# Hybrid retention and attention layers, then mixed attention and expert mixture

A Trainium2 kernel in raw Bass, and a series of changes to it. Each change is traced through the code, then its result is given.

Two layers, each a `Fori` trip, run gated retention, sink attention, mixing and a feed-forward block on 272 tokens; a second stage on 256 tokens then runs two kinds of attention, layer norms, routing and sixteen experts. Weights arrive in groups of four slots in `raw`; ACT copies each slot to `w_hi`, DVE forms the remainder `w_lo`, and PE sums three products per block into `lin[0]` or `lin[1]`. ACT and DVE also evaluate the nonlinear parts, with PE results passing through `ps`. Every engine has its own program, and semaphores such as `chunk_done`, `split_ready` and `acc_free` order slots, accumulators and activations by running counts. Within one engine, drains or semaphore waits separate a write from the next read of the same bytes.

## The inputs

The reference program's inputs, by name, type and shape:

~~~text
x: float32 [1, 256, 1024]
meta_tokens: float32 [16, 1024]
w_in: float32 [2, 1024, 5888]
w_ret_o: float32 [2, 1024, 1024]
w_att_o: float32 [2, 512, 1024]
w_mix_o: float32 [2, 1024, 1024]
w_ff1: float32 [2, 1024, 4096]
w_ff2: float32 [2, 4096, 1024]
norm_mix_pre: float32 [2, 1024]
norm_mix_post: float32 [2, 1024]
norm_ff_pre: float32 [2, 1024]
norm_ff_post: float32 [2, 1024]
ret_decay: float32 [2, 2, 8]
attn_sink: float32 [2, 8]
w_in_2: float32 [1, 1024, 3072]
g_sb_2: float32 [1, 512]
g_dil_2: float32 [1, 512]
w_out_2: float32 [1, 1024, 1024]
ln1_g_2: float32 [1, 1024]
ln1_b_2: float32 [1, 1024]
ln2_g_2: float32 [1, 1024]
ln2_b_2: float32 [1, 1024]
rel_bias_2: float32 [32, 8]
w_router_2: float32 [1024, 16]
b_router_2: float32 [16]
w_gate_2: float32 [1, 16, 1024, 1024]
w_up_2: float32 [1, 16, 1024, 1024]
w_down_2: float32 [1, 16, 1024, 1024]
~~~

## The kernel

This version passes the check below. Parts that the changes do not touch are left out, as marked.

~~~python
from contextlib import ExitStack
import concourse.bass as bass
from concourse import mybir
F32 = mybir.dt.float32
F32R = mybir.dt.float32r
ALU = mybir.AluOpType
ACT = mybir.ActivationFunctionType
AX = mybir.AxisListType
D = 1024
SEQ = 256
META = 16
TOK = SEQ + META
LAYERS = 2
KT = D // 128
PAIRS = 4
D_FF = 4 * D
FF_HALVES = 2
FF_BLOCKS = D_FF // 128 // FF_HALVES
EXPERTS = 16
TILES = [(0, 128), (128, 128), (256, TOK - 256)]
SPAN = 2 * TOK
ALPHA = 2.0 ** 0.25
RMS_EPS, HEAD_EPS, LN_EPS = 1e-6, 1e-6, 1e-5
NEG = -1e30
SLOTS = 4
G_GATE, G_SIG, G_RET, G_ATT = 0, 2, 6, 10
G_RETO, G_ATTO, G_MIX, G_FF = 12, 14, 15, 17
G_HALF = 8
G_LAYER = 33
G_QKV = LAYERS * G_LAYER
G_OUT = G_QKV + 6
G_EXP = G_OUT + 2
G_END = G_EXP + 6 * EXPERTS
GROUPS = G_END + 1
A_GATE, A_SIG, A_RET, A_ATT, A_RETO, A_ATTO, A_MIX, A_FF = 0, 4, 12, 20, 23, 27, 31, 35
A_HALF = 12
A_LAYER = 59
A_QKV = LAYERS * A_LAYER
A_OUT = A_QKV + 12
A_EXP = A_OUT + 4
C_GAIN, C_DECAY, C_SINK, C_LAYER = 0, 32, 48, 56
C_LN, C_GHEAD, C_BROUTER, C_SECOND = 0, 32, 40, 56
LN_SETS = 6
def load_exp_ln(nc, act):
    act.add_instruction(mybir.InstLoadActFuncSet(
        name=nc.get_next_instruction_name(), engine=mybir.EngineType.Activation,
        act_func_set_id=LN_SETS, ins=[], outs=[]))
def build_program(nc, weights, h_in, layer_par, second_par, rope, toeplitz, att_mask, squares,
                  stick, bias_map, bias_add, rel_bias, w_router, tie_order, out):
    with ExitStack() as ctx:
        def sb(name, shape, dt=F32):
            return ctx.enter_context(nc.sbuf_tensor(name, shape, dt))
        def sem(name):
            return ctx.enter_context(nc.semaphore(name))
# ... lines 55 to 92 left out
        def two_tiles(t):
            axes = "p a n -> p (a n)"
            return t[:, :, :].rearrange(axes)[:, 0:2 * 384].rearrange("p (j n) -> p j n", j=2)
# ... lines 96 to 106 left out
        bias_dram = nc.dram_tensor("bias_dram", (8, 512), F32).ap()
        PERM_R, PERM_A, CENTER, IDENT, ONES_D, ONES_HEAD, ONES_HALF, AFTER, ALL_ONES, FLIP = range(10)
        lin = [ctx.enter_context(nc.psum_tensor(f"lin{i}", [128, 512], F32)) for i in range(2)]
        ps = [ctx.enter_context(nc.psum_tensor(f"ps{i}", [128, 512], F32)) for i in range(6)]
# ... lines 111 to 155 left out
        N_CONST = 12
        block = ctx.enter_context(nc.Block())
        def at(t, i, n=TOK, p=slice(0, 128)):
            if type(i) is int:
                return t[p, i, 0:n]
            return t[p, bass.ds(i, 1), 0:n].rearrange("p a n -> p (a n)")
        def col(t, i):
            return t[:, bass.ds(i, 1)] if type(i) is not int else t[:, i:i + 1]
        @block.sync
# ... lines 165 to 179 left out
        def _(pool):
            pool.wait_ge(brow_s, 1)
            pool.dma_start(bias_dram, brow[:, :]).then_inc(bias_stored, 16)
            pool.wait_ge(bias_stored, 16)
            pool.wait_ge(mix_ready, LAYERS)
            for first, start, n in ((0, 128, 128), (128, 0, 256)):
                src = bass.AP(bias_dram.tensor, start, [[1, 128], [512, 8], [1, n]])
                pool.dma_start(head_bias[:, :, first:first + n], src).then_inc(bias_s, 16)
        @block.tensor
        def _(pe):
            def chunk_mm(g, s, bank, rhs, kts, n, first=True, last=True, lhs_k=0, done=True):
                hi, lo = rhs
                steps = len(kts)
                for i, k in enumerate(kts):
                    pe.matmul(lin[bank][:, 0:n], w_lo[:, s, lhs_k + i, :], hi[:, k, 0:n],
                              start=first and i == 0, stop=False)
                    pe.matmul(lin[bank][:, 0:n], w_hi[:, s, lhs_k + i, :], lo[:, k, 0:n],
                              start=False, stop=False)
                    mm = pe.matmul(lin[bank][:, 0:n], w_hi[:, s, lhs_k + i, :], hi[:, k, 0:n],
                                   start=False, stop=last and i == steps - 1)
                if done:
                    mm.then_inc(chunk_done, 1)
                return mm
            def chunk(g, s, bank, a, rhs, kts, n, first=True, last=True):
                pe.wait_ge(split_ready, g * SLOTS + (s + 1 + SLOTS))
                if first:
                    pe.wait_ge(acc_free[bank], a + 1)
                chunk_mm(g, s, bank, rhs, kts, n, first, last)
            def group(g, a, rhs, n):
                for s in range(SLOTS):
                    chunk(g, s, s % 2, a + s // 2, rhs, range(KT), n)
            def norm(w):
                pe.wait_ge(norm_sum, w + 1)
                pe.matmul(ps[0][:, 0:TOK], sq[:, ONES_D, :], row_sum[:, 0:TOK], start=True, stop=True)\
                    .then_inc(norm_bc, 1)
            X = (x_hi, x_lo)
            FF = (f_hi, f_lo)
            pe.sem_inc(chunk_done, SLOTS)
            pe.wait_ge(consts, 16 * N_CONST)
            pe.matmul(ps[5][0:8, :], relb[:, :], bmap[:, :], start=True, stop=True).then_inc(bmm_s, 1)
            with pe.Fori(0, LAYERS) as l:
                G = l * G_LAYER
                A = l * A_LAYER
                norm(l * 4)
                with pe.Fori(0, 2) as i:
                    pe.wait_ge(u_lo, l * 2 + 1)
                    group(G + G_GATE + i, A + A_GATE + i * 2, X, TOK)
                with pe.Fori(0, 4) as i:
                    group(G + G_SIG + i, A + A_SIG + i * 2, X, TOK)
                with pe.Fori(0, PAIRS) as i:
                    u = l * PAIRS + i
                    group(G + G_RET + i, A + A_RET + i * 2, X, TOK)
                    for j in range(2):
                        pe.wait_ge(ret_raw, u * 4 + j + 1)
                        pe.matmul(ps[j][:, 0:TOK], sq[:, PERM_R, :], raw_qk[:, j, :],
# ... lines 235 to 257 left out
                    for j in range(2):
                        pe.wait_ge(squared, u * 2 + j + 1)
                        pe.matmul(ps[bank[j][1]][:, 0:TOK], sq[:, ONES_HEAD, :], head_sq[:, j, :],
                                  start=True, stop=True).then_inc(var_done, 1)
                for s in range(SLOTS):
                    chunk(G + G_ATT, s, s % 2, A + A_ATT + s // 2, X, range(KT), TOK)
                for s in range(2):
                    chunk(G + G_ATT + 1, s, s % 2, A + A_ATT + 2, X, range(KT), TOK)
                for s in range(2, SLOTS):
                    pe.drain()
                    pe.wait_ge(split_ready, (G + G_ATT + 1) * SLOTS + (s + 1 + SLOTS))
                    pe.sem_inc(chunk_done, 1)
                pe.wait_ge(a_raw, l * 2 + 1)
                pe.matmul(ps[0][:, 0:TOK], sq[:, PERM_A, :], raw_qk[:, 1, :], start=True, stop=True)\
                    .then_inc(a_perm, 1)
                pe.wait_ge(a_raw, l * 2 + 2)
                for t, (t0, tn) in enumerate(TILES):
                    mm = pe.matmul(ps[2][0:tn, t * 128:(t + 1) * 128], raw_v[:, 0, t0:t0 + tn],
                                   sq[:, IDENT, :], start=True, stop=True)
                mm.then_inc(a_vt, 1)
                with pe.Fori(0, PAIRS) as i:
                    u = l * PAIRS + i
                    pe.wait_ge(a_rot, l + 1)
                    pe.wait_ge(a_v, l + 1)
                    pe.wait_ge(a_stage, u + 1)
                    pe.matmul(ps[0][:, 0:TOK], sq[:, PERM_A, :], raw_qk[:, 0, :], start=True, stop=True)\
                        .then_inc(a_qperm, 1)
                    pe.wait_ge(a_qrot, u + 1)
                    for j in range(2):
                        p = slice(64 * j, 64 * j + 64)
                        for t, (t0, tn) in enumerate(TILES):
                            mm = pe.matmul(ps[3 * j + t][0:tn, 0:TOK], q_rot[p, t0:t0 + tn], k_rot[p, :],
                                           start=True, stop=True)
# ... lines 291 to 296 left out
                                                  sq[0:tn, IDENT, 0:tn])
                        mm.then_inc(a_pt, 1)
                    for j in range(2):
                        p = slice(64 * j, 64 * j + 64)
                        pe.wait_ge(a_ptc, u * 2 + j + 1)
                        for k, (k0, kn) in enumerate(TILES):
                            mm = pe.matmul(ps[3 * j][p, 0:TOK], v_tok[0:kn, 0, k, p], prob_t[0:kn, j, k, :],
                                           start=k == 0, stop=k == 2)
                        mm.then_inc(a_o, 1)
                with pe.Fori(0, 2) as i:
                    pe.wait_ge(y_lo, (l + 1) * 2 * PAIRS)
                    group(G + G_RETO + i, A + A_RETO + i * 2, FF, TOK)
                pe.wait_ge(a_lo, (l + 1) * 2 * PAIRS)
                for s in range(SLOTS):
                    pe.wait_ge(split_ready, (G + G_ATTO) * SLOTS + (s + 1 + SLOTS))
                    for b in range(2):
                        pe.wait_ge(acc_free[b], A + A_ATTO + s + 1)
                        chunk_mm(0, s, b, FF, range(8, 12), TOK, lhs_k=4 * b, done=b == 1)
                with pe.Fori(0, 2) as i:
                    pe.wait_ge(m_lo, l + 1)
                    group(G + G_MIX + i, A + A_MIX + i * 2, X, TOK)
                norm(l * 4 + 1)
                norm(l * 4 + 2)
                with pe.Fori(0, FF_HALVES) as f:
                    with pe.Fori(0, 4) as i:
                        pe.wait_ge(u_lo, l * 2 + 2)
                        group(G + G_FF + f * G_HALF + i, A + A_FF + f * A_HALF + i * 2, X, TOK)
                    with pe.Fori(0, 4) as i:
                        pe.wait_ge(f_lo_s, (l * FF_HALVES + f + 1) * FF_BLOCKS)
                        for s in range(SLOTS):
                            chunk(G + G_FF + 4 + f * G_HALF + i, s, s // 2, A + A_FF + 8 + f * A_HALF + i, FF,
                                  range(KT * (s % 2), KT * (s % 2) + KT), TOK, first=s % 2 == 0, last=s % 2 == 1)
                norm(l * 4 + 3)
            pe.wait_ge(x1_lo, 1)
            with pe.Fori(0, 6) as i:
                group(i + G_QKV, i * 2 + A_QKV, X, SEQ)
            def stage_values(u):
                pe.wait_ge(s_stage, u + 1)
                for t in range(2):
                    mm = pe.matmul(ps[2][:, t * 128:(t + 1) * 128], raw_v[:, 0, t * 128:(t + 1) * 128],
                                   sq[:, IDENT, :], start=True, stop=True)
                mm.then_inc(s_vt, 1)
            def head_output(u, ready):
                pe.wait_ge(s_v, u + 1)
                for j in range(2):
                    p = slice(64 * j, 64 * j + 64)
                    pe.wait_ge(ready, ready_at(u, j))
                    pe.matmul(ps[4][p, 0:SEQ], v_tok[:, 0, 0, p], prob_tf[:, j, 0:SEQ], start=True, stop=False)
                    mm = pe.matmul(ps[4][p, 128:SEQ], v_tok[:, 0, 1, p], prob_tf[:, j, SEQ:384],
                                   start=False, stop=True)
                mm.then_inc(s_o, 1)
                pe.wait_ge(s_sq, u + 1)
                pe.matmul(ps[5][:, 0:SEQ], sq[:, ONES_HALF, :], head_sq[:, 0, 0:SEQ], start=True, stop=True)\
                    .then_inc(s_var, 1)
            with pe.Fori(0, PAIRS) as u:
                def ready_at(u, j):
                    return u * 2 + j + 1
# ... lines 354 to 359 left out
                for j in range(2):
                    pe.wait_ge(s_L, u * 2 + j + 1)
                    L = log_rest[:, j, :]
# ... lines 363 to 366 left out
                head_output(u, s_am)
            pe.wait_ge(bias_s, 32)
            with pe.Fori(0, PAIRS) as n:
                def ready_at(u, j):
                    return (u - PAIRS) * 2 + j + 1
# ... lines 372 to 381 left out
                for j in range(2):
                    pe.wait_ge(d_prob, n * 2 + j + 1)
                    P = prob_flat[:, j, :]
# ... lines 385 to 391 left out
            def layer_norm(k):
                pe.wait_ge(ln_s1, k + 1)
                pe.matmul(ps[0][:, 0:SEQ], sq[:, ONES_D, :], row_sum[:, 0:SEQ], start=True, stop=True)\
                    .then_inc(ln_mean, 1)
                pe.wait_ge(ln_s2, k + 1)
                pe.matmul(ps[1][:, 0:SEQ], sq[:, ONES_D, :], row_sum[:, 0:SEQ], start=True, stop=True)\
                    .then_inc(ln_var, 1)
# ... lines 399 to 410 left out
            for e in range(EXPERTS):
                if e >= 2:
                    pe.wait_ge(rt_all, e - 1)
                pe.matmul(ps[4 + e % 2][:, 0:SEQ], sq[0:EXPERTS, IDENT, e:e + 1].broadcast_to((EXPERTS, 128)), gate_row[:, :], start=True, stop=True)\
                    .then_inc(rt_bc, 1)
            pe.wait_ge(x1_lo, 2)
            with pe.Fori(0, EXPERTS) as e:
                with pe.Fori(0, 4) as i:
                    group(e * 6 + i + G_EXP, e * 12 + i * 2 + A_EXP, X, SEQ)
                with pe.Fori(0, 2) as i:
                    pe.wait_ge(hid_lo, e * KT + KT)
                    group(e * 6 + i + (G_EXP + 4), e * 12 + i * 2 + (A_EXP + 8), FF, SEQ)
            layer_norm(1)
        @block.scalar
        def _(act):
            A_ = nc.scalar.activation
            def split(g, s):
                act.wait_ge(landed[s], (g + 1) * 16)
                act.wait_ge(chunk_done, g * SLOTS + (s + 1))
                A_(w_hi[:, s, :, :], raw[:, s, :, :], ACT.Copy).then_inc(hi_ready, 1)
            def ahead(g, s):
                split(g + (s + 2) // SLOTS, (s + 2) % SLOTS)
            def product(g, s):
                act.wait_ge(chunk_done, g * SLOTS + (s + 1 + SLOTS))
            def power_half(dst, src, scale, bias):
                A_(dst, src, ACT.Ln, scale=scale, bias=bias)
                act.drain()
                return A_(dst, dst, ACT.Exp, scale=-0.5)
            def evac(g, s, dst, func=ACT.Copy, scale=1.0):
                product(g, s)
                return A_(dst, lin[s % 2][:, 0:TOK], func, scale=scale)
            act.wait_ge(set_up, 1)
            split(0, 0)
            split(0, 1)
            with act.Fori(0, LAYERS) as l:
                G = l * G_LAYER
                load_exp_ln(nc, act)
                act.wait_ge(lay_ready, l + 1)
                A_(decay_rate[:, :], lay[:, C_DECAY:C_DECAY + 16], ACT.Exp).then_inc(rate_ready, 1)
                act.wait_ge(h_ready, l * 2 + 1)
                A_(wide[:, :, :], h[:, :, :], ACT.Square).then_inc(norm_sq, 1)
# ... lines 452 to 461 left out
                with act.Fori(0, 4) as i:
                    for s in range(SLOTS):
                        ahead(G + G_SIG + i, s)
                        evac(G + G_SIG + i, s, at(gates, i * 4 + (s + KT)), ACT.Sigmoid).then_inc(acc_free[s % 2], 1)
                act.drain().then_inc(gates_ready, 1)
                load_exp_ln(nc, act)
                with act.Fori(0, PAIRS) as i:
# ... lines 469 to 509 left out
                A_(v_tok[:, 0, 0:2, :], ps[2][:, 0:256].rearrange("p (t n) -> p t n", t=2), ACT.Copy)
                A_(v_tok[0:16, 0, 2, :], ps[2][0:16, 256:384], ACT.Copy).then_inc(a_v, 1)
                act.drain()
                with act.Fori(0, PAIRS) as i:
# ... lines 514 to 542 left out
                with act.Fori(0, 2) as i:
                    for s in range(SLOTS):
                        ahead(G + G_MIX + i, s)
                        if s == 0:
                            act.wait_ge(m_lo, l + 1)
                        evac(G + G_MIX + i, s, at(wide, i * 4 + s)).then_inc(acc_free[s % 2], 1)
                act.drain().then_inc(mix_ready, 1)
# ... lines 550 to 559 left out
                with act.Fori(0, FF_HALVES) as f:
                    with act.Fori(0, 4) as i:
                        for s in range(SLOTS):
                            ahead(G + G_FF + f * G_HALF + i, s)
                            act.wait_ge(f_act, (l * FF_HALVES + f) * FF_BLOCKS + i * 4 + (s + 1))
                            A_(at(f_hi, i * 4 + s), head_y[:, s % 2, :], ACT.Copy).then_inc(f_hi_s, 1)
                    with act.Fori(0, 4) as i:
                        for s in range(SLOTS):
                            ahead(G + G_FF + 4 + f * G_HALF + i, s)
                act.wait_ge(y_sum, l + 1)
                A_(gates[:, 0:KT, :], wide[:, :, :], ACT.Square).then_inc(norm_sq, 1)
                act.wait_ge(norm_bc, l * 4 + 4)
# ... lines 572 to 580 left out
            def stage(block0, u):
                A_(raw_qk[:, 0, 0:SEQ], at(gates, block0, SEQ), ACT.Copy, scale=0.125)
                A_(raw_qk[:, 1, 0:SEQ], at(gates, block0 + 1, SEQ), ACT.Copy)
                A_(raw_v[:, 0, 0:SEQ], at(gates, block0 + 2, SEQ), ACT.Copy)
                act.drain().then_inc(s_stage, 1)
                act.wait_ge(s_vt, u + 1)
                A_(v_tok[:, 0, 0:2, :], ps[2][:, 0:256].rearrange("p (t n) -> p t n", t=2), ACT.Copy)\
                    .then_inc(s_v, 1)
            def finish(u):
                act.wait_ge(s_o, u + 1)
                A_(head_sq[:, 0, 0:SEQ], ps[4][:, 0:SEQ], ACT.Square).then_inc(s_sq, 1)
                act.wait_ge(s_var, u + 1)
                power_half(head_rstd[:, 0, 0:SEQ], ps[5][:, 0:SEQ], 1.0, eps[:, 0:1]).then_inc(s_rs, 1)
                act.wait_ge(s_y, u + 1)
                A_(at(x_hi, u, SEQ), head_y[:, 0, 0:SEQ], ACT.Copy).then_inc(s_hi, 1)
                act.wait_ge(s_lo, u + 1)
            with act.Fori(0, PAIRS) as u:
# ... lines 598 to 606 left out
                for j in range(2):
                    act.wait_ge(s_arg, u * 2 + j + 1)
                    A_(prob_tf[:, j, :], prob_flat[:, j, :], ACT.Exp).then_inc(s_a, 1)
                finish(u)
            with act.Fori(0, PAIRS) as n:
                u = n + PAIRS
                stage(n * 3 + 12, u)
                for j in range(2):
                    act.wait_ge(d_max, n * 2 + j + 1)
                    P = prob_flat[:, j, :]
                    A_(P[:, 0:128], ps[j][:, 0:128], ACT.Exp, bias=small[:, j, 1, 0:1], accum_out=small[:, j, 2, 0:1])
                    A_(P[:, 128:384], ps[j][:, 128:384], ACT.Exp, bias=small[:, j, 1, 1:2],
                       accum_out=small[:, j, 2, 1:2]).then_inc(d_exp, 1)
                for j in range(2):
                    act.wait_ge(d_pt, n * 2 + j + 1)
                    T = prob_tf[:, j, :]
# ... lines 623 to 627 left out
            def layer_norm(k):
                act.wait_ge(ln_c, k + 1)
                A_(gates[:, 0:KT, 0:SEQ], wide[:, :, 0:SEQ], ACT.Square).then_inc(ln_sq, 1)
                act.wait_ge(ln_var, k + 1)
                power_half(rstd[:, 0:SEQ], ps[1][:, 0:SEQ], 1.0, eps[:, 1:2]).then_inc(ln_rs, 1)
# ... lines 633 to 659 left out
        def _(dve):
            TT, TS, STT = nc.vector.tensor_tensor, nc.vector.tensor_scalar, nc.vector.scalar_tensor_tensor
            def split(g, s):
                dve.wait_ge(hi_ready, g * SLOTS + (s + 1))
                TT(w_lo[:, s, :, :], raw[:, s, :, :], w_hi[:, s, :, :], ALU.subtract).then_inc(split_ready, 1)
            def ahead(g, s):
                split(g + (s + 2) // SLOTS, (s + 2) % SLOTS)
            def product(g, s):
                dve.wait_ge(chunk_done, g * SLOTS + (s + 1 + SLOTS))
            def norm_sums(w, src):
                dve.wait_ge(norm_sq, w + 1)
                nc.vector.tensor_reduce(row_sum[:, :], src[:, 0:KT, :].rearrange("p k n -> p n k"), AX.X, ALU.add)\
                    .then_inc(norm_sum, 1)
                dve.wait_ge(norm_rstd, w + 1)
            def scaled_input(w, which, gain):
                norm_sums(w, wide)
                for k in range(KT):
                    STT(wide[:, k, :], h[:, k, :], lay[:, gain + k:gain + k + 1], rstd[:, :],
                        ALU.mult, ALU.mult).then_inc(u_ready, 1)
                for k in range(KT):
                    dve.wait_ge(u_hi, which * KT + k + 1)
                    TT(x_lo[:, k, :], wide[:, k, :], x_hi[:, k, :], ALU.subtract)
                dve.drain().then_inc(u_lo, 1)
            def add_normed(w, gain):
                norm_sums(w, gates)
                for k in range(KT):
                    STT(wide[:, k, :], wide[:, k, :], lay[:, gain + k:gain + k + 1], rstd[:, :], ALU.mult, ALU.mult)
                dve.drain()
                for k in range(KT):
                    TT(h[:, k, :], h[:, k, :], wide[:, k, :], ALU.add)
                dve.drain().then_inc(h_ready, 1)
            def rope(dst, raw_in, turned, tab):
                TT(head_sq[:, 0, :], raw_in, rope_t[:, tab, :], ALU.mult)
                TT(head_sq[:, 1, :], turned, rope_t[:, tab + 1, :], ALU.mult)
                dve.drain()
                return TT(dst, head_sq[:, 0, :], head_sq[:, 1, :], ALU.add)
            dve.memset(eps[:, 0:1], RMS_EPS)
            dve.memset(eps[:, 1:2], LN_EPS)
            dve.memset(small[:, :, :, :], 1.0)
            dve.drain().then_inc(set_up, 1)
            dve.sem_inc(split_ready, SLOTS)
            dve.sem_inc(acc_free[0], 1)
            dve.sem_inc(acc_free[1], 1)
            dve.wait_ge(h_in_s, 16)
            dve.wait_ge(consts, 16 * N_CONST)
            dve.sem_inc(h_ready, 1)
            dve.wait_ge(bmm_s, 1)
            TT(brow[:, :], ps[5][0:8, :], badd[:, :], ALU.add).then_inc(brow_s, 1)
            split(0, 0)
            split(0, 1)
            with dve.Fori(0, LAYERS) as l:
                G = l * G_LAYER
                nc.vector.tensor_copy(lay[:, :], at(par, l, C_LAYER)).then_inc(lay_ready, 1)
                dve.drain()
                scaled_input(l * 4, l * 2, C_GAIN)
                with dve.Fori(0, 6) as i:
                    for s in range(SLOTS):
                        ahead(G + G_GATE + i, s)
                with dve.Fori(0, PAIRS) as i:
                    dve.wait_ge(gates_ready, l + 1)
                    dve.wait_ge(rate_ready, l + 1)
                    u = l * PAIRS + i
                    g = G + G_RET + i
                    for j in range(2):
                        TS(decay[:, j, :], dist[:, 0, :], col(decay_rate, i * 2 + j), None, ALU.mult)
                    dve.drain()
                    for j in range(2):
                        STT(decay[:, j, :], dist[:, 1, :], col(decay_rate, i * 2 + (8 + j)), decay[:, j, :],
                            ALU.mult, ALU.add).then_inc(decay_arg, 1)
                    ahead(g, 0)
                    ahead(g, 1)
# ... lines 731 to 751 left out
                    for j in range(2):
                        dve.wait_ge(y_hi, u * 2 + j + 1)
                        TT(at(f_lo, i * 2 + j), head_y[:, j, :], at(f_hi, i * 2 + j), ALU.subtract)
                    dve.drain().then_inc(y_lo, 2)
                for s in range(SLOTS):
                    ahead(G + G_ATT, s)
                for s in range(SLOTS):
                    ahead(G + G_ATT + 1, s)
                dve.wait_ge(a_perm, l + 1)
                rope(k_rot[:, :], raw_qk[:, 1, :], ps[0][:, 0:TOK], 6).then_inc(a_rot, 1)
                dve.drain()
                with dve.Fori(0, PAIRS) as i:
                    u = l * PAIRS + i
                    dve.wait_ge(a_qperm, u + 1)
                    rope(q_rot[:, :], raw_qk[:, 0, :], ps[0][:, 0:TOK], 4).then_inc(a_qrot, 1)
                    dve.drain()
                    for j in range(2):
                        dve.wait_ge(a_scores, u * 2 + j + 1)
                        nc.vector.tensor_copy(sink_col[:, j:j + 1], col(lay, i * 2 + (C_SINK + j)))
                        dve.drain()
                        for t, (t0, tn) in enumerate(TILES):
                            nc.vector.tensor_tensor_reduce(
                                prob[0:tn, j, t, :], ps[3 * j + t][0:tn, 0:TOK], mask[0:tn, t, :], 1.0,
                                sink_col[0:tn, j:j + 1], ALU.add, ALU.max, small[0:tn, j, 0, t:t + 1])
                        dve.drain()
                        TS(small[:, j, 1, 0:3], small[:, j, 0, 0:3], -1.0, None, ALU.mult).then_inc(a_max, 1)
                    for j in range(2):
                        dve.wait_ge(a_exp, u * 2 + j + 1)
                        TT(small[:, j, 2, 0:3], small[:, j, 2, 0:3], small[:, j, 3, 0:3], ALU.add)
                        dve.drain()
                        nc.vector.reciprocal(small[:, j, 2, 0:3], small[:, j, 2, 0:3])
                        dve.drain()
                        for t, (t0, tn) in enumerate(TILES):
                            TS(prob[0:tn, j, t, :], prob[0:tn, j, t, :], small[0:tn, j, 2, t:t + 1], None, ALU.mult)
                        dve.drain().then_inc(a_prob, 1)
                    for j in range(2):
# ... lines 788 to 791 left out
                with dve.Fori(0, 2) as i:
                    for s in range(SLOTS):
                        ahead(G + G_RETO + i, s)
                        product(G + G_RETO + i, s)
                        TT(at(wide, i * 4 + s), lin[s % 2][:, 0:TOK], at(gates, i * 4 + (s + KT)), ALU.mult)\
                            .then_inc(acc_free[s % 2], 1)
                dve.drain()
                for s in range(SLOTS):
                    ahead(G + G_ATTO, s)
                    product(G + G_ATTO, s)
                    for b in range(2):
                        TT(head_y[:, b, :], lin[b][:, 0:TOK], gates[:, 2 * KT + 2 * s + b, :], ALU.mult)\
                            .then_inc(acc_free[b], 1)
                    dve.drain()
                    for b in range(2):
                        TT(wide[:, 2 * s + b, :], wide[:, 2 * s + b, :], head_y[:, b, :], ALU.add)\
                            .then_inc(m_ready, 1)
                    dve.drain()
                for k in range(KT):
                    dve.wait_ge(m_hi, l * KT + k + 1)
                    TT(x_lo[:, k, :], wide[:, k, :], x_hi[:, k, :], ALU.subtract)
                dve.drain().then_inc(m_lo, 1)
                with dve.Fori(0, 2) as i:
                    for s in range(SLOTS):
# ... lines 816 to 821 left out
                with dve.Fori(0, FF_HALVES) as f:
                    with dve.Fori(0, 4) as i:
                        g = G + G_FF + f * G_HALF + i
                        n = (l * FF_HALVES + f) * FF_BLOCKS + i * 4
                        for s in range(SLOTS):
                            ahead(g, s)
                            product(g, s)
                            dst = head_y[:, s % 2, :]
                            TS(dst, lin[s % 2][:, 0:TOK], 0.0, None, ALU.max).then_inc(acc_free[s % 2], 1)
                            dve.drain()
                            TT(dst, dst, dst, ALU.mult).then_inc(f_act, 1)
                            dve.wait_ge(f_hi_s, n + (s + 1))
                            TT(at(f_lo, i * 4 + s), dst, at(f_hi, i * 4 + s), ALU.subtract).then_inc(f_lo_s, 1)
                            dve.drain()
                    with dve.Fori(0, 4) as i:
                        g = G + G_FF + 4 + f * G_HALF + i
                        for s in range(SLOTS):
                            ahead(g, s)
                            if s % 2 == 1:
                                product(g, s)
                                b = s // 2
                                dst = at(wide, i * 2 + b)
                                TT(dst, lin[b][:, 0:TOK], dst, ALU.add).then_inc(acc_free[b], 1)
                    dve.drain()
                dve.drain().then_inc(y_sum, 1)
                add_normed(l * 4 + 3, C_GAIN + 24)
            dve.wait_ge(x1_hi, 1)
            TT(x_lo[:, :, 0:SEQ], h[:, :, META:TOK], x_hi[:, :, 0:SEQ], ALU.subtract).then_inc(x1_lo, 1)
            dve.drain()
            with dve.Fori(0, 6) as i:
                for s in range(SLOTS):
                    ahead(i + G_QKV, s)
            def finish(u):
                dve.wait_ge(s_rs, u + 1)
                STT(head_y[:, 0, 0:SEQ], ps[4][:, 0:SEQ], col(par2, u + C_GHEAD), head_rstd[:, 0, 0:SEQ],
                    ALU.mult, ALU.mult).then_inc(s_y, 1)
                dve.wait_ge(s_hi, u + 1)
                TT(at(x_lo, u, SEQ), head_y[:, 0, 0:SEQ], at(x_hi, u, SEQ), ALU.subtract).then_inc(s_lo, 1)
                dve.drain()
            with dve.Fori(0, PAIRS) as u:
                for j in range(2):
                    dve.wait_ge(s_log, u * 2 + j + 1)
                    sp_ = prob_flat[:, j, :]
                    L = log_rest[:, j, :]
                    STT(L, ps[j][:, 0:384], 0.0, sp_, ALU.max, ALU.add)
                    dve.drain()
                    TT(L, L, tri[:, 1, :], ALU.mult)
                    STT(sp_, ps[j][:, 0:384], 0.0, sp_, ALU.min, ALU.subtract)
                    dve.drain().then_inc(s_L, 1)
                for j in range(2):
                    dve.wait_ge(s_btw, u * 2 + j + 1)
                    TT(prob_flat[:, j, :], prob_flat[:, j, :], ps[j][:, 0:384], ALU.add).then_inc(s_arg, 1)
                for j in range(2):
                    dve.wait_ge(s_a, u * 2 + j + 1)
                    TT(prob_tf[:, j, :], prob_tf[:, j, :], tri[:, 0, :], ALU.mult).then_inc(s_am, 1)
                finish(u)
            with dve.Fori(0, PAIRS) as n:
                u = n + PAIRS
                for j in range(2):
                    dve.wait_ge(d_S, n * 2 + j + 1)
                    nc.vector.tensor_reduce(small[:, j, 0, 0:1], ps[j][:, 0:128], AX.X, ALU.max)
                    nc.vector.tensor_reduce(small[:, j, 0, 1:2], ps[j][:, 128:384], AX.X, ALU.max)
                    dve.drain()
                    TS(small[:, j, 1, 0:2], small[:, j, 0, 0:2], -1.0, None, ALU.mult).then_inc(d_max, 1)
                for j in range(2):
                    dve.wait_ge(d_exp, n * 2 + j + 1)
                    P = prob_flat[:, j, :]
                    nc.vector.reciprocal(small[:, j, 2, 0:2], small[:, j, 2, 0:2])
                    dve.drain()
                    TS(P[:, 0:128], P[:, 0:128], small[:, j, 2, 0:1], None, ALU.mult)
                    TS(P[:, 128:384], P[:, 128:384], small[:, j, 2, 1:2], None, ALU.mult)
                    dve.drain().then_inc(d_prob, 1)
                finish(u)
            with dve.Fori(0, 2) as i:
                for s in range(SLOTS):
                    ahead(i + G_OUT, s)
                    product(i + G_OUT, s)
                    src = h[:, bass.ds(i * 4 + s, 1), META:TOK].rearrange("p a n -> p (a n)")
                    STT(at(wide, i * 4 + s, SEQ), src, ALPHA, lin[s % 2][:, 0:SEQ], ALU.mult, ALU.add)\
                        .then_inc(acc_free[s % 2], 1)
            dve.drain()
            def layer_norm(k, dst):
                nc.vector.tensor_reduce(row_sum[:, 0:SEQ], wide[:, :, 0:SEQ].rearrange("p k n -> p n k"),
                                        AX.X, ALU.add).then_inc(ln_s1, 1)
                dve.wait_ge(ln_mean, k + 1)
                for t in range(KT):
                    TT(wide[:, t, 0:SEQ], wide[:, t, 0:SEQ], ps[0][:, 0:SEQ], ALU.subtract)
                dve.drain().then_inc(ln_c, 1)
                dve.wait_ge(ln_sq, k + 1)
                nc.vector.tensor_reduce(row_sum[:, 0:SEQ], gates[:, 0:KT, 0:SEQ].rearrange("p k n -> p n k"),
                                        AX.X, ALU.add).then_inc(ln_s2, 1)
                dve.wait_ge(ln_rs, k + 1)
                for t in range(KT):
                    TT(wide[:, t, 0:SEQ], wide[:, t, 0:SEQ], rstd[:, 0:SEQ], ALU.mult)
                dve.drain()
                c = C_LN + 16 * k
                for t in range(KT):
                    TS(dst[:, t, 0:SEQ], wide[:, t, 0:SEQ], par2[:, c + t:c + t + 1],
                       par2[:, c + 8 + t:c + 9 + t], ALU.mult, ALU.add)
                dve.drain().then_inc(ln_out, 1)
# ... lines 922 to 941 left out
            def others_ahead(t, values, n_in, width, dst):
# ... lines 943 to 954 left out
                dve.drain()
                nc.vector.tensor_reduce(dst, cmp[:, t, 0, 0:m].rearrange("p (a b) -> p a b", b=n_in), AX.X, ALU.add)
                dve.drain()
            for t in range(2):
                R = lambda i, n=16: rt[:, t, i, 0:n]
# ... lines 960 to 963 left out
                dve.drain()
                nc.vector.tensor_reduce(R(7, 4), R(6).rearrange("p (g e) -> p g e", e=4), AX.X, ALU.add)
                dve.drain()
                others_ahead(t, R(7, 4), 4, 4, R(8, 4))
                TS(R(9, 4), R(8, 4), 0.5, None, ALU.is_lt)
                nc.vector.reciprocal(rt[:, t, 9, 4:8], R(7, 4))
                dve.drain()
                TT(rt[:, t, 10, 0:4], R(9, 4), rt[:, t, 9, 4:8], ALU.mult)
# ... lines 972 to 976 left out
            dve.wait_ge(rt_t, 1)
            nc.vector.tensor_copy(gate_row[:, :], ps[3][0:EXPERTS, 0:SEQ]).then_inc(rt_row, 1)
            TS(wide[:, :, 0:SEQ], h[:, :, 0:SEQ], ALPHA, None, ALU.mult)
            dve.wait_ge(rt_all, EXPERTS)
            dve.drain()
            with dve.Fori(0, EXPERTS) as e:
                with dve.Fori(0, 4) as i:
                    g = e * 6 + i + G_EXP
                    for j in range(2):
                        n = e * 8 + i * 2 + (j + 1)
                        ahead(g, 2 * j)
                        ahead(g, 2 * j + 1)
                        dve.wait_ge(silu_s, n)
                        TT(head_sq[:, j, 0:SEQ], raw_v[:, j, 0:SEQ], at(gates, e, SEQ), ALU.mult)
                        dve.drain()
                        product(g, 2 * j + 1)
                        TT(head_y[:, j, 0:SEQ], head_sq[:, j, 0:SEQ], lin[1][:, 0:SEQ], ALU.mult)\
                            .then_inc(acc_free[1], 1)
                        dve.drain().then_inc(hid_s, 1)
                        dve.wait_ge(hid_hi, n)
                        TT(at(f_lo, i * 2 + j, SEQ), head_y[:, j, 0:SEQ], at(f_hi, i * 2 + j, SEQ), ALU.subtract)\
                            .then_inc(hid_lo, 1)
                with dve.Fori(0, 2) as i:
                    g = e * 6 + i + (G_EXP + 4)
                    for s in range(SLOTS):
                        ahead(g, s)
                        product(g, s)
                        dst = at(wide, i * 4 + s, SEQ)
                        TT(dst, lin[s % 2][:, 0:SEQ], dst, ALU.add).then_inc(acc_free[s % 2], 1)
                dve.drain()
            layer_norm(1, wide)
_INS = ["weights", "h_in", "layer_par", "second_par", "rope", "toeplitz", "att_mask", "squares", "stick",
        "bias_map", "bias_add", "rel_bias", "w_router", "tie_order"]
def feature_blocks(v):
    import numpy as np
    v = np.asarray(v)
    return np.moveaxis(v.reshape(*v.shape[:-1], -1, 128), -1, 0)
# ... lines 1014 to 1016 left out
    def tile_rows(w):
        return w.reshape(-1, 128, w.shape[-1]).transpose(1, 0, 2)
    def put(at, w, block, k0=0):
        weights[at] = w[:, k0:k0 + KT, block * 128:(block + 1) * 128].reshape(128, -1)
# ... lines 1021 to 1068 left out
def bucket(dist):
    import math
    import numpy as np
    d = np.maximum(dist, 0)
    ratio = np.log(np.maximum(d, 1).astype(np.float32) / np.float32(16)) / np.float32(math.log(2048 / 16))
    large = np.minimum(16 + (ratio * np.float32(16)).astype(np.int32), 31)
    return np.where(d < 16, d, large)
def tables():
# ... lines 1077 to 1081 left out
    for at, (theta, dim) in ((0, (10000.0, 64)), (4, (500000.0, 16))):
# ... lines 1083 to 1088 left out
        for n, t in enumerate((cos / 8, sin / 8, cos, sin)):
            rope[:, at + n] = np.tile(t, (2, 1))
# ... lines 1091 to 1112 left out
    bias_add = np.tile(add, (8, 1))
    own, other = np.arange(4)[:, None], np.arange(4)[None, :]
    tie_order = np.tile((other < own).astype(f).ravel(), (128, 4))
    return dict(rope=rope, toeplitz=toeplitz, att_mask=att_mask, squares=np.ascontiguousarray(squares),
                stick=stick, bias_map=bias_map, bias_add=bias_add, tie_order=tie_order)
def kernel(**inputs):
# ... lines 1119 to 1139 left out
    args = [nc.dram_tensor(n, a.shape, mybir.dt.from_np(a.dtype), kind="ExternalInput").ap()
            for n, a in arrays.items()]
    args.append(nc.dram_tensor("y_out", (128, KT, SEQ), F32, kind="ExternalOutput").ap())
# ... lines 1143 to 1147 left out
~~~

## The check

Each version is built for the chip and then run in the instruction-level simulator with its race detector on. The run must end, and the outputs must be finite and agree with the reference within bounds. A version can fail by a data race (a PSUM bank conflict among them), a semaphore race, a deadlock, NaN or inf, wrong values, a read of memory that it has not written, or a refusal by the build. The simulator fills memory that was never written with NaN and refuses most reads of bytes that still belong to an earlier tile.

## Change 1, to the kernel above

~~~diff
--- before.py
+++ after.py
@@ -221,8 +221,8 @@
                 G = l * G_LAYER
                 A = l * A_LAYER
                 norm(l * 4)
+                pe.wait_ge(u_lo, l * 2 + 1)
                 with pe.Fori(0, 2) as i:
-                    pe.wait_ge(u_lo, l * 2 + 1)
                     group(G + G_GATE + i, A + A_GATE + i * 2, X, TOK)
                 with pe.Fori(0, 4) as i:
                     group(G + G_SIG + i, A + A_SIG + i * 2, X, TOK)
@@ -264,9 +264,8 @@
                 for s in range(2):
                     chunk(G + G_ATT + 1, s, s % 2, A + A_ATT + 2, X, range(KT), TOK)
                 for s in range(2, SLOTS):
-                    pe.drain()
                     pe.wait_ge(split_ready, (G + G_ATT + 1) * SLOTS + (s + 1 + SLOTS))
-                    pe.sem_inc(chunk_done, 1)
+                    pe.drain().then_inc(chunk_done, 1)
                 pe.wait_ge(a_raw, l * 2 + 1)
                 pe.matmul(ps[0][:, 0:TOK], sq[:, PERM_A, :], raw_qk[:, 1, :], start=True, stop=True)\
                     .then_inc(a_perm, 1)
@@ -275,10 +274,10 @@
                     mm = pe.matmul(ps[2][0:tn, t * 128:(t + 1) * 128], raw_v[:, 0, t0:t0 + tn],
                                    sq[:, IDENT, :], start=True, stop=True)
                 mm.then_inc(a_vt, 1)
+                pe.wait_ge(a_rot, l + 1)
+                pe.wait_ge(a_v, l + 1)
                 with pe.Fori(0, PAIRS) as i:
                     u = l * PAIRS + i
-                    pe.wait_ge(a_rot, l + 1)
-                    pe.wait_ge(a_v, l + 1)
                     pe.wait_ge(a_stage, u + 1)
                     pe.matmul(ps[0][:, 0:TOK], sq[:, PERM_A, :], raw_qk[:, 0, :], start=True, stop=True)\
                         .then_inc(a_qperm, 1)
@@ -303,8 +302,8 @@
                             mm = pe.matmul(ps[3 * j][p, 0:TOK], v_tok[0:kn, 0, k, p], prob_t[0:kn, j, k, :],
                                            start=k == 0, stop=k == 2)
                         mm.then_inc(a_o, 1)
+                pe.wait_ge(y_lo, (l + 1) * 2 * PAIRS)
                 with pe.Fori(0, 2) as i:
-                    pe.wait_ge(y_lo, (l + 1) * 2 * PAIRS)
                     group(G + G_RETO + i, A + A_RETO + i * 2, FF, TOK)
                 pe.wait_ge(a_lo, (l + 1) * 2 * PAIRS)
                 for s in range(SLOTS):
@@ -312,17 +311,17 @@
                     for b in range(2):
                         pe.wait_ge(acc_free[b], A + A_ATTO + s + 1)
                         chunk_mm(0, s, b, FF, range(8, 12), TOK, lhs_k=4 * b, done=b == 1)
+                pe.wait_ge(m_lo, l + 1)
                 with pe.Fori(0, 2) as i:
-                    pe.wait_ge(m_lo, l + 1)
                     group(G + G_MIX + i, A + A_MIX + i * 2, X, TOK)
                 norm(l * 4 + 1)
                 norm(l * 4 + 2)
+                pe.wait_ge(u_lo, l * 2 + 2)
                 with pe.Fori(0, FF_HALVES) as f:
                     with pe.Fori(0, 4) as i:
-                        pe.wait_ge(u_lo, l * 2 + 2)
                         group(G + G_FF + f * G_HALF + i, A + A_FF + f * A_HALF + i * 2, X, TOK)
+                    pe.wait_ge(f_lo_s, (l * FF_HALVES + f + 1) * FF_BLOCKS)
                     with pe.Fori(0, 4) as i:
-                        pe.wait_ge(f_lo_s, (l * FF_HALVES + f + 1) * FF_BLOCKS)
                         for s in range(SLOTS):
                             chunk(G + G_FF + 4 + f * G_HALF + i, s, s // 2, A + A_FF + 8 + f * A_HALF + i, FF,
                                   range(KT * (s % 2), KT * (s % 2) + KT), TOK, first=s % 2 == 0, last=s % 2 == 1)
@@ -417,8 +416,8 @@
             with pe.Fori(0, EXPERTS) as e:
                 with pe.Fori(0, 4) as i:
                     group(e * 6 + i + G_EXP, e * 12 + i * 2 + A_EXP, X, SEQ)
+                pe.wait_ge(hid_lo, e * KT + KT)
                 with pe.Fori(0, 2) as i:
-                    pe.wait_ge(hid_lo, e * KT + KT)
                     group(e * 6 + i + (G_EXP + 4), e * 12 + i * 2 + (A_EXP + 8), FF, SEQ)
             layer_norm(1)
         @block.scalar
@@ -715,9 +714,9 @@
                 with dve.Fori(0, 6) as i:
                     for s in range(SLOTS):
                         ahead(G + G_GATE + i, s)
+                dve.wait_ge(gates_ready, l + 1)
+                dve.wait_ge(rate_ready, l + 1)
                 with dve.Fori(0, PAIRS) as i:
-                    dve.wait_ge(gates_ready, l + 1)
-                    dve.wait_ge(rate_ready, l + 1)
                     u = l * PAIRS + i
                     g = G + G_RET + i
                     for j in range(2):
@@ -762,13 +761,12 @@
                 dve.drain()
                 with dve.Fori(0, PAIRS) as i:
                     u = l * PAIRS + i
+                    nc.vector.tensor_copy(sink_col[:, :], lay[:, bass.ds(i * 2 + C_SINK, 2)])
                     dve.wait_ge(a_qperm, u + 1)
                     rope(q_rot[:, :], raw_qk[:, 0, :], ps[0][:, 0:TOK], 4).then_inc(a_qrot, 1)
                     dve.drain()
                     for j in range(2):
                         dve.wait_ge(a_scores, u * 2 + j + 1)
-                        nc.vector.tensor_copy(sink_col[:, j:j + 1], col(lay, i * 2 + (C_SINK + j)))
-                        dve.drain()
                         for t, (t0, tn) in enumerate(TILES):
                             nc.vector.tensor_tensor_reduce(
                                 prob[0:tn, j, t, :], ps[3 * j + t][0:tn, 0:TOK], mask[0:tn, t, :], 1.0,
@@ -988,8 +986,8 @@
                         ahead(g, 2 * j + 1)
                         dve.wait_ge(silu_s, n)
                         TT(head_sq[:, j, 0:SEQ], raw_v[:, j, 0:SEQ], at(gates, e, SEQ), ALU.mult)
+                        product(g, 2 * j + 1)
                         dve.drain()
-                        product(g, 2 * j + 1)
                         TT(head_y[:, j, 0:SEQ], head_sq[:, j, 0:SEQ], lin[1][:, 0:SEQ], ALU.mult)\
                             .then_inc(acc_free[1], 1)
                         dve.drain().then_inc(hid_s, 1)
~~~

The change hoists PE and DVE waits out of loops, hangs two `chunk_done` increments on `pe.drain()`, swaps `product` with a drain, and replaces the per-head `sink_col` copies with one two-column copy per pair. Two things are to be checked: whether the `sink_col` copy has landed before `tensor_tensor_reduce` reads it and overwrites no value still needed, and whether each hoisted wait covers every iteration of its loop.

The new copy stands on DVE at the head of each pair and moves columns 48 + 2i and 49 + 2i of `lay`, one per head; the last pair takes 54 and 55, inside `C_LAYER = 56`. `rope` drains DVE before its final sum, and another `dve.drain()` follows before the first `tensor_tensor_reduce`, so both columns have landed. The next pair's copy comes behind the waits on `a_exp` for both heads and the drains carrying `a_prob`, so the old pair's six reduces are finished.

No hoisted threshold contains the index of the loop it leaves. `y_lo` needs 8(l + 1) and gains 2 in each of 4 pairs; `hid_lo` needs 8e + 8 and gains 8 per expert; the `f_lo_s` wait stays inside `f` and needs 16 per half. Counts only grow, so one passing before the first trip covers all trips.

The PE drain carrying `chunk_done` waits until the engine is idle, as the Trainium skill's PSUM page states. In the expert loop, `product` and the drain both still precede the multiply that reads `head_sq` and `lin[1]`.

Verdict: it passes the check.

Result: the version passed the check.

## Change 2, on top of change 1

~~~diff
--- before.py
+++ after.py
@@ -761,7 +761,6 @@
                 dve.drain()
                 with dve.Fori(0, PAIRS) as i:
                     u = l * PAIRS + i
-                    nc.vector.tensor_copy(sink_col[:, :], lay[:, bass.ds(i * 2 + C_SINK, 2)])
                     dve.wait_ge(a_qperm, u + 1)
                     rope(q_rot[:, :], raw_qk[:, 0, :], ps[0][:, 0:TOK], 4).then_inc(a_qrot, 1)
                     dve.drain()
~~~

The change deletes the DVE copy that loads two columns of `lay` into `sink_col` at the top of each attention pair. Two things are to be checked: whether `sink_col` holds the current pair's sink values when `tensor_tensor_reduce` takes it as its starting value, and whether every other reader of `sink_col` finds written bytes for that pair.

In the version it starts from, `nc.vector.tensor_copy(sink_col[:, :], lay[:, bass.ds(i * 2 + C_SINK, 2)])` moves columns 48 + 2i and 49 + 2i of `lay` into `sink_col` for pair `i`. The per-head copies of the kernel had already given way to it. The diff removes this statement and keeps the reader: `tensor_tensor_reduce` takes `sink_col[0:tn, j:j + 1]` as its starting value for `ALU.max`. Between the loop head and that reader, DVE now only waits on `a_qperm`, writes `head_sq` and `q_rot` in `rope`, drains, and waits on `a_scores`. So in layer 0, pair 0, head 0, the first entry of `TILES` makes DVE read 128 partitions of column 0 that hold nothing.

The other reads fare the same. Entries 1 and 2 of `TILES` read 128 and 16 partitions of that column, and `j = 1` reads column 1, which the deleted copy filled as well. The program does not get that far: the first reduce reads `sink_col` from memory that the kernel has not written.

Verdict: it reads memory that it has not written, or goes out of bounds.

Result: the version read memory that it had not written, or went out of bounds.

~~~text
RuntimeError: Attempt to read data for sbuf tensor sink_col (id: 29) accessed memory that's uninitialized
~~~

## Change 3, on top of change 1

~~~diff
--- before.py
+++ after.py
@@ -264,8 +264,9 @@
                 for s in range(2):
                     chunk(G + G_ATT + 1, s, s % 2, A + A_ATT + 2, X, range(KT), TOK)
                 for s in range(2, SLOTS):
+                    pe.drain()
                     pe.wait_ge(split_ready, (G + G_ATT + 1) * SLOTS + (s + 1 + SLOTS))
-                    pe.drain().then_inc(chunk_done, 1)
+                    pe.sem_inc(chunk_done, 1)
                 pe.wait_ge(a_raw, l * 2 + 1)
                 pe.matmul(ps[0][:, 0:TOK], sq[:, PERM_A, :], raw_qk[:, 1, :], start=True, stop=True)\
                     .then_inc(a_perm, 1)
@@ -302,8 +303,8 @@
                             mm = pe.matmul(ps[3 * j][p, 0:TOK], v_tok[0:kn, 0, k, p], prob_t[0:kn, j, k, :],
                                            start=k == 0, stop=k == 2)
                         mm.then_inc(a_o, 1)
-                pe.wait_ge(y_lo, (l + 1) * 2 * PAIRS)
                 with pe.Fori(0, 2) as i:
+                    pe.wait_ge(y_lo, (l + 1) * 2 * PAIRS)
                     group(G + G_RETO + i, A + A_RETO + i * 2, FF, TOK)
                 pe.wait_ge(a_lo, (l + 1) * 2 * PAIRS)
                 for s in range(SLOTS):
@@ -714,9 +715,9 @@
                 with dve.Fori(0, 6) as i:
                     for s in range(SLOTS):
                         ahead(G + G_GATE + i, s)
-                dve.wait_ge(gates_ready, l + 1)
-                dve.wait_ge(rate_ready, l + 1)
                 with dve.Fori(0, PAIRS) as i:
+                    dve.wait_ge(gates_ready, l + 1)
+                    dve.wait_ge(rate_ready, l + 1)
                     u = l * PAIRS + i
                     g = G + G_RET + i
                     for j in range(2):
~~~

The change splits the PE drain and `chunk_done` increment around the `split_ready` wait, and moves the waits on `y_lo`, `gates_ready` and `rate_ready` into their loops. Two things are to be checked: whether all earlier matmuls on the released slots have completed when `pe.sem_inc(chunk_done, 1)` executes, and whether the thresholds of the moved waits are reachable on every iteration and guard the first read.

Group `G + G_ATT + 1` has matmuls only for slots 0 and 1; slots 2 and 3 are counted by hand. For each, PE runs `pe.drain()`, the wait on `split_ready`, then `pe.sem_inc(chunk_done, 1)`. The Trainium skill's PSUM page says that a drain waits for the engine to go fully idle, and no matmul stands between the drain and the increment; the kernel above has the same three lines. Chunks 0 and 1, and the chunks of group `G + G_ATT` that last read slots 2 and 3, are therefore complete and counted first. The wait between can be met: with 4 preset on `chunk_done`, ACT's split of slot 2 asks PE only for slot 2 of the group before, which PE has finished.

`y_lo` gains 2 in each of 4 retention pairs, which DVE finishes before it turns to `G_RETO`, so 8(l + 1) is met without PE's loop. ACT raises `rate_ready` and `gates_ready` once per layer, against `l + 1`. None of the thresholds contains `i`; each wait opens the trip, before `group` reads `FF` and before `TS` reads `decay_rate`, and later trips pass on the same count.

Verdict: it passes the check.

Result: the version passed the check.
